# A change to a kernel

A Trainium2 kernel in raw Bass. Each change is traced through the code before it is run; then its result is given, and at the end why.

## The inputs

From the reference program:

~~~python
D_MODEL = 1024
BATCH = 1
SEQ = 256
DEPTH = 2
N_MIXERS = 2
N_POOL_GROUPS = 4
POOL_GROUP = D_MODEL // N_POOL_GROUPS
POOL_WINDOWS = (2, 4, 8, 16)
N_HEADS = 16
QK_NOPE = 64
QK_ROPE = 32
V_HEAD = 64
Q_LORA = D_MODEL // 4
KV_LORA = D_MODEL // 8
ROPE_THETA = 10000.0
D_FF = 11 * D_MODEL // 4
Q_BLOCK = 128
EPS = 1e-6
N_MOD = 9
N_POOL_LAYERS = (DEPTH + 1) // 2
N_MLA_LAYERS = DEPTH // 2
ATTN_SCALE = (QK_NOPE + QK_ROPE) ** -0.5
DEPTH_2 = 1
N_HEADS_A = 8
N_KV_HEADS_A = 2
HEAD_DIM_A = 64
IDX_HEADS = 8
IDX_DIM = 64
TOPK_MAX = 256
CONV_CH = 512
CONV_WIDTH = 31
N_MEM = 256
MEM_HEADS = 4
MEM_HEAD_DIM = 128
N_BRANCHES = 3
N_GROUPS = 4
EXPERTS_PER_GROUP = 8
N_EXPERTS = N_GROUPS * EXPERTS_PER_GROUP
TOP_K_INNER = 2
D_FF_EXPERT = 256
IN_COLS = sum(SPLIT_SIZES)
_drawn_inputs = setup_inputs
def setup_inputs(seed=0):
    out = dict(first_inputs(seed))
    for name, value in second_inputs(seed + 1).items():
        if name != "x":
            out[name + "_2"] = value
    return out
def setup_inputs(seed=0):
    import zlib
    import numpy as np
    out = dict(_drawn_inputs(seed))
    spreads = {}
    factors = {'pool_b': 2.883,
     'mla_q_norm': 4.269,
     'g_mix_2': 3.305,
     'b_gate_2': 8.0,
     'g_qa_2': 8.0,
     'g_ka_2': 8.0,
     'g_idx_k_2': 5.437,
     'conv_b_2': 8.0,
     'ln_g_2': 15.05,
     'ln_b_2': 37.712,
     'g_mem_2': 8.0,
     'g_qm_2': 8.0,
     'g_km_2': 8.0,
     'b_rg_2': 64.0,
     'b_re_2': 58.167,
     'g_ffn_2': 7.681}
    for name, (base, spread) in spreads.items():
        noise = np.random.default_rng([zlib.crc32(name.encode()), seed]).standard_normal(out[name].shape)
        drawn = base * np.exp(spread * noise) if base else spread * noise
        out[name] = __import__('jax').numpy.asarray(drawn.astype(out[name].dtype))
    for name, factor in factors.items():
        out[name] = (out[name] * factor).astype(out[name].dtype)
    return out
~~~

## The kernel

This version passes the check below. Parts that the changes do not touch are left out, as marked.

~~~python
from contextlib import ExitStack
import numpy as np
import concourse.bass as bass
from concourse import mybir
F32 = mybir.dt.float32
F32R = mybir.dt.float32r
I32 = mybir.dt.int32
AF = mybir.ActivationFunctionType
ALU = mybir.AluOpType
AX_X = mybir.AxisListType.X
P = 128
T = 2
S = 256
D = 1024
# ... lines 15 to 29 left out
CONVW = 31
# ... lines 31 to 46 left out
    def put(self, *name):
        self.n += 1
        if name:
            self.same(*name)
        return 1
# ... lines 52 to 71 left out
        self.later, self.rate, self.after = Later(), 1.5, None
        self.holder = {}
    def wait_ge(self, sem, value):
        if value > self.top.get(sem.name, 0):
            self.e.wait_ge(sem, value)
            self.top[sem.name] = value
    def own(self):
        self.wait_ge(self.sem, self.values.n)
# ... lines 80 to 82 left out
        if bank in self.holder:
# ... lines 84 to 176 left out
def build(nc, I, out_ap):
    ctx = ExitStack()
    with ctx:
# ... lines 180 to 183 left out
        pe_done, act_done, dve_done = sem("pe_done"), sem("act_done"), sem("dve_done")
        tp, ta, tv = Values(), Values(), Values()
        PS = ctx.enter_context(nc.psum_tensor("banks", [P, 8, 512], F32))
        PB = [PS[:, i, :] for i in range(8)]
# ... lines 188 to 190 left out
        ident = sb("ident", [P, P])
# ... lines 192 to 195 left out
        G = [Gs[:, i, :] for i in range(3)]
# ... lines 197 to 202 left out
        full = sb("full", [P, 2, 512])
# ... lines 204 to 207 left out
        st = sb("st", [P, 278])
# ... lines 209 to 221 left out
        def ypsum2(t):
            return PS[:, 2 * t:2 * t + 2, :].rearrange("p a b -> p (a b)")
# ... lines 224 to 236 left out
        xn = Arena()(T, D)
        xf = xn.rearrange("p a b -> p (a b)")
        XN_END = T * D
        dgx = [xn[:, 0, t * P:(t + 1) * P] for t in range(T)]
# ... lines 241 to 245 left out
        stk0, stk1, stk2 = G[2][0:8, 256:384], G[2][0:96, 0:128], G[2][0:48, 128:256]
# ... lines 247 to 258 left out
        rc = A(4, S)
        pbb, psr = A(256), A(256)
        psb = A(D)
        mrow = xn
        A = Arena(XN_END)
        lat = xf[:, 0:832].rearrange("p (a b) -> p a b", b=416)
        qr = A(T, 1536)
        kr = A(T, 1536)
        vr = A(T, 1024)
        cqT = xf[:, 1024:1536].rearrange("p (a b) -> p a b", b=S)
        ckT = xf[:, 1536:1792]
        ropeC = A(2, T, 16)
        qk = [wide_bufs[0], wide_bufs[1]]
        pr4 = [wide_bufs[2], A(512)]
        tmp4 = [full[:, 0, :], full[:, 1, :]]
        pT4 = [G[0][:, 0:512], G[0][:, 512:1024]]
        krv = kr.rearrange("p t (h d) -> p t h d", d=96)
        qrv = qr.rearrange("p t (h d) -> p t h d", d=96)
        A = Arena(XN_END)
        QK = A(T, 19, 64)
        V = A(T, 128)
        QM_AT = A.at
        QM = A(T, 4, 128)
        wi = A(T, 8)
        gqk = A(3, 64)
        gqm = A(2, 128)
        rp32 = A(2, T, 32)
        cw = A(4, CONVW)
        uT = A(4, 286)
        mask = A(T, S)
        score = A(T, S)
        pr6 = [wide_bufs[2], adab[:, :]]
        ga = A(2, T, 512)
        om = xf[:, 0:1024].rearrange("p (t n) -> p t n", t=T)
        ca = xf[:, 1024:2048].rearrange("p (t n) -> p t n", t=T)
        gm = [G[1].rearrange("p (t n) -> p t n", t=T), ca]
        gc = QK.rearrange("p t a b -> p (t a b)")[:, 0:2048].rearrange("p (c t n) -> p c t n", c=2, t=T)
        yc = G[0].rearrange("p (k n) -> p k n", n=S)
        ht = G[2]
        pT6 = [ht[:, 0:512], ht[:, 512:1024]]
        KM, VM = kvm[:, 0, :, :], kvm[:, 1, :, :]
        KMv = KM.rearrange("p t (h d) -> p t h d", d=P)
        cwr = om[0:CONVW, 0, :]
        dg = [v[:, t, h * P:(h + 1) * P] for v in (mask, score) for t in range(T) for h in range(2)]
        grow = ht
        A = Arena(XN_END)
        hf = A(KD, S)
        lg = A(T, 36)
        sm_ = A(T, 128)
        A = Arena(QM_AT)
        wr = A(KD, 36)
        rbias = A(36)
        tie = A(8)
        tri = A(2, P)
        iota = A(P)
        sel = [A(T, P) for _ in range(2)]
        share = [A(8) for _ in range(2)]
        xo = A(T, D)
        gx = xn
        chunks, units, main_chunks = plan(I)
        main_units = sum(2 for c in chunks[:main_chunks] if c[4])
        kv_units = [u for u, un in enumerate(units) if chunks[un[0]][0] == ("kv",)]
        k_end, v_end = kv_units[4], kv_units[7] + 1
        unit_of = {}
        for u, (m, h, kk, n) in enumerate(units):
            unit_of[m, h] = u
        ring = [sem(f"ring{i}") for i in range(NRAW)]
        ada_ring = [sem(f"ada_ring{i}") for i in range(NADA)]
        landed, fills = [], [0] * NRAW
        for m, c in enumerate(chunks):
            fills[m % NRAW] += 16 * len(c[1])
            landed.append(fills[m % NRAW])
        def take_unit(eng, key):
            u = eng.unit_at
            m, h, kk, n = units[u]
            assert chunks[m][0][:len(key)] == key, (chunks[m][0], key)
            assert m == eng.chunk_at, (m, eng.chunk_at, key)
            eng.unit_at += 1
            eng.chunk_at += h
            return u, kk, n
        def take_raw(eng, key):
            m = eng.chunk_at
            k, pieces, kk, n, conv = chunks[m]
            assert k[:len(key)] == key and not conv, (k, key)
            eng.chunk_at += 1
            return m, raw[m % NRAW][:, 0:kk * n].rearrange("p (k n) -> p k n", n=n)
        def stream(sp, lo, hi):
# ... lines 346 to 361 left out
        def split_high(act, upto):
            while may_split(act, upto):
# ... lines 364 to 369 left out
                act.e.activation(uh[r][:, 0:w], raw[m % NRAW][:, h * w:(h + 1) * w], AF.Copy).then_inc(
# ... lines 371 to 419 left out
        def tile_products(pe, u, kk, n, k, t, lhi, llo, ready, banks, s0, s1, cols=None):
# ... lines 421 to 437 left out
        def linear(pe, key, K, lhi, llo, ready, banks, first=True, last=True, mid=None, tiles=T, done=None,
                   by_tile=False, mid_k=None):
# ... lines 440 to 457 left out
        def linear_by_tile(pe, key, held, k0, K, lhi, llo, ready, banks, begin=True, mid=None, done=None,
                           mid_at=None):
# ... lines 460 to 481 left out
        def keep_busy(pe, b, n):
            pe.take(b)
            pe.wait_ge(loaded("ident"), 16)
            pe.wait_ge(loaded("sum4"), 16)
            for _ in range(n):
                pe.e.matmul(PB[b][:, 0:P], ident[:, :], sum4[:, :], start=True, stop=True)
# ... lines 488 to 492 left out
        def ada_parts_pe(pe, a, b):
# ... lines 494 to 496 left out
            pe.wait_ge(loaded("ident"), 16)
            pe.wait_ge(loaded("ada_b"), 16)
            pe.take(b)
            pe.e.matmul(PB[b][0:32, :], ident[0:36, r:r + 1].to_broadcast([36, 32]), adab[0:36, :],
# ... lines 501 to 515 left out
        def ada_copy_act(act, a, b, buf):
            act.wait_ge(pe_done, tp("ada_p", a))
            act.own()
            act.e.activation(buf, PB[b], AF.Copy).then_inc(act_done, ta.put("ada_c", a))
# ... lines 520 to 535 left out
        def ada_end_dve(dve, a, b):
# ... lines 537 to 539 left out
            if kind == 2:
                g = G[s % 3][:, half * 512:half * 512 + 512]
                dve.wait_ge(loaded(f"G{s}"), 16)
# ... lines 543 to 573 left out
        def ada_sums_dve(dve, a):
# ... lines 575 to 593 left out
            dve.wait_ge(loaded("ident"), 16)
            dve.wait_ge(loaded("ada_b"), 16)
            dve.own()
            dve.e.scalar_tensor_tensor(buf[0:36, :], adab[0:36, :], ident[0:36, r:r + 1], buf[0:36, :], ALU.mult,
# ... lines 598 to 629 left out
        def squares_act(act, dst, src, *name, junk=full[:, :, :].rearrange("p a b -> p (a b)")):
            act.own()
            act.e.activation(junk, src, AF.Square, accum_out=dst).then_inc(act_done, ta.put(*name))
        def diag_act(act, q, wait_x, **kw):
            for t in range(T):
                wait_x(t)
                squares_act(act, st[:, 4 + t:5 + t], x[:, t, :], "xsq", q, t, **kw)
            rstd_act(act, ("diag", q), st[:, 4:6], D)
        def diag_dve(dve, q):
# ... lines 639 to 641 left out
            for t in range(T):
                dve.e.tensor_scalar(dgx[t], ident[:, :], st[:, 6 + t:7 + t], None, ALU.mult).then_inc(
                    dve_done, tv.put("dg", q, t))
        def turn_pe(pe, q, K, src, ready, bk=(4, 5, 6, 7), diag=False, last=("tl",), by=None, groups=None):
            ready()
            pe.wait_ge(loaded("ident"), 16)
            for g in range(K // 2) if groups is None else groups:
                b = bk[g % len(bk)]
                pe.take(b)
                for k in range(2):
                    for t in range(T):
# ... lines 653 to 655 left out
                        else:
                            mm = pe.e.transpose(o, src(t, 2 * g + k), ident[:, :])
# ... lines 658 to 662 left out
        def full_parts(g):
            return full[:, g % 2, :].rearrange("p (k n) -> p k n", n=S)
        def plain_act(act, q, K, dst, bk=(4, 5, 6, 7), groups=None):
            for g in range(K // 2) if groups is None else groups:
                act.wait_ge(pe_done, tp("T", q, g))
                act.e.activation(dst[:, 2 * g:2 * g + 2, :], bank_parts(bk[g % len(bk)]), AF.Copy).then_inc(
# ... lines 669 to 675 left out
        def scaled_act(act, q, K, dst, groups=None, ahead=1):
            for g in range(K // 2) if groups is None else groups:
                act.wait_ge(dve_done, tv("tf", q, g))
                act.e.activation(dst[:, 2 * g:2 * g + 2, :], full_parts(g), AF.Copy).then_inc(
# ... lines 680 to 685 left out
        def scaled_dve(dve, q, K, dst_h, dst_l, scale, bias, bk=(4, 5, 6, 7), groups=None, ahead=0):
            for g in range(K // 2) if groups is None else groups:
                dve.wait_ge(pe_done, tp("T", q, g))
                dve.own()
                for k in range(2):
                    tf = dve.e.tensor_scalar(full_parts(g)[:, k, :], bank_parts(bk[g % len(bk)])[:, k, :], scale(2 * g + k),
# ... lines 692 to 703 left out
        def pre_pe(pe, s):
            pe.later.flush()
            if s:
                turn_pe(pe, s, KD, lambda t, k: x[:, t, k * P:(k + 1) * P],
                        lambda: pe.wait_ge(dve_done, tv("dg", s, 1)), bk=turn_banks(s), diag=True, last=("tf",))
# ... lines 709 to 723 left out
        def post_act(act, s, *name):
# ... lines 725 to 727 left out
            squares_act(act, st[:, 4:5], ypsum2(0), "sq", s, 0)
            act.wait_ge(dve_done, tv("mul", s, 1))
            squares_act(act, st[:, 5:6], ypsum2(1), "sq", s, 1)
            rstd_act(act, ("post", s), st[:, 4:6], D)
        def post_dve(dve, s, weight, *name):
            dve.wait_ge(pe_done, tp(*name))
            dve.own()
            dve.e.tensor_tensor(xn[:, 1, :], ypsum2(1), G[s % 3], ALU.mult).then_inc(dve_done, tv.put("mul", s, 1))
            dve.wait_ge(act_done, ta("sq", s, 0))
            dve.e.tensor_tensor(xn[:, 0, :], ypsum2(0), G[s % 3], ALU.mult).then_inc(dve_done, tv.put("mul", s, 0))
            dve.wait_ge(act_done, ta("sq", s, 1))
            update_dve(dve, s, weight)
        def update_dve(dve, s, weight):
            rstd_dve(dve, ("post", s), st[:, 6:8], st[:, 4:6], D, weight)
            dve.own()
            for t in range(T):
                dve.e.scalar_tensor_tensor(x[:, t, :], xn[:, t, :], st[:, 6 + t:7 + t], x[:, t, :], ALU.mult,
                                           ALU.add).then_inc(dve_done, tv.put("x", s, t))
        def modulated(q):
            return lambda k: ab[:, q, 0, k:k + 1], lambda k: ab[:, q, 1, k:k + 1]
        def edge_frees(pe, s):
            for t in range(T):
                for b in YB[t]:
                    pe.frees(b, dve_done, tv, "x", s, t)
        def y_frees(pe, *name):
            for t in range(T):
                for b in YB[t]:
                    pe.frees(b, dve_done, tv, *name)
        y_junk = AR[:, XN_END:XN_END + D]
        EDGE_BANKS = (4, 5, 6, 7)
        def edge_part(t, g):
            return full[:, g // 2, (g % 2) * 256:(g % 2) * 256 + 256].rearrange("p (k n) -> p k n", n=P)
        def edge_columns(buf, t, g):
            return buf[:, 2 * g:2 * g + 2, t * P:(t + 1) * P]
        def edge_turn_pe(pe, q, t):
            pe.wait_ge(dve_done, tv("dg", q, t))
            for g in range(4):
                b = EDGE_BANKS[g]
                pe.take(b)
                for k in (2 * g, 2 * g + 1):
                    mm = pe.e.matmul(PB[b][:, (k % 2) * P:(k % 2 + 1) * P], x[:, t, k * P:(k + 1) * P], dgx[t],
                                     start=True, stop=True)
                mm.then_inc(pe_done, tp.put("T", q, t, g))
                pe.frees(b, dve_done, tv, "tf", q, t, g)
        def edge_ready(pe, q):
            return lambda k, t: pe.wait_ge(dve_done, tv("tl", q, t, k // 2))
        def edge_pe(pe, s, q, key, banks, done):
            keep_busy(pe, EDGE_BANKS[3], 16)
            edge_turn_pe(pe, q, 0)
            linear_by_tile(pe, key, 4, 0, KD, lh, ll, edge_ready(pe, q), banks,
                           mid=lambda: edge_turn_pe(pe, q, 1), mid_at=3, done=done)
        def edge_act(act, s, q, key, silu, more=True):
            def high(t, g):
                act.wait_ge(dve_done, tv("tf", q, t, g))
                act.e.activation(edge_columns(hh, t, g), edge_part(t, g), AF.Copy).then_inc(
                    act_done, ta.put("th", q, t, g))
            def x_root(t):
                rstd_act(act, ("diag", q, t), st[:, 104 + t:105 + t], D, o=2 + t)
            act.wait_ge(loaded("sum4"), 16)
            act.e.activation(st[:, 258:259], sum4[:, 0:1], AF.Sqrt).then_inc(act_done, ta.put())
            for t in range(T):
# ... lines 789 to 797 stand in the diff
            act.wait_ge(dve_done, tv("x", s, 1))
            squares_act(act, st[:, 105:106], x[:, 1, :], junk=xn[:, 1, :])
            x_root(1)
            for t in range(T):
                for g in range(2 - 2 * t, 4):
                    high(t, g)
                if t == 0 and silu:
                    silu_table_act(act)
            held_act(act, key, 4)
            if more:
                split_high(act, act.unit_at + NUNIT - 2)
        def edge_dve(dve, s, q, key, weight, scale, bias, more=True):
            def scaled(t, g):
                b = EDGE_BANKS[g]
                dve.wait_ge(pe_done, tp("T", q, t, g))
                dve.own()
                for k in (2 * g, 2 * g + 1):
                    dve.e.tensor_scalar(edge_part(t, g)[:, k % 2, :], PB[b][:, (k % 2) * P:(k % 2 + 1) * P], scale(k),
                                        bias(k), ALU.mult, ALU.add).then_inc(dve_done, tv.put())
                tv.same("tf", q, t, g)
            def low(t, g):
                dve.wait_ge(act_done, ta("th", q, t, g))
                dve.e.tensor_tensor(edge_columns(hl, t, g), edge_part(t, g), edge_columns(hh, t, g).bitcast(F32),
                                    ALU.subtract).then_inc(dve_done, tv.put("tl", q, t, g))
            def update(t):
                dve.own()
                dve.e.scalar_tensor_tensor(x[:, t, :], xn[:, t, :], st[:, 102 + t:103 + t], x[:, t, :], ALU.mult,
                                           ALU.add).then_inc(dve_done, tv.put("x", s, t))
            def x_rstd(t):
                rstd_dve(dve, ("diag", q, t), st[:, 106 + t:107 + t], st[:, 104 + t:105 + t], D, o=2 + t)
                dve.own()
# ... lines 829 to 836 stand in the diff
            y_gain(0)
            y_rstd(0)
            update(0)
            y_gain(1)
            x_rstd(0)
            y_rstd(1)
            scaled(0, 0)
            scaled(0, 1)
            low(0, 0)
            update(1)
            low(0, 1)
            scaled(0, 2)
            scaled(0, 3)
            low(0, 2)
            x_rstd(1)
            low(0, 3)
            split_low(dve, dve.unit_at + 3)
            scaled(1, 0)
            scaled(1, 1)
            low(1, 0)
            scaled(1, 2)
            low(1, 1)
            scaled(1, 3)
            low(1, 2)
            low(1, 3)
            held_dve(dve, key, 4)
            if more:
                split_low(dve, dve.unit_at + NUNIT - 2)
        def up_banks(b):
            return AB if b else (YB[0][0], YB[0][1])
        def ffn_pe(pe, q, nb, up, down, ready, between, tail=None, begun=False, edge=False):
            def spread(b):
                pe.wait_ge(dve_done, tv("ug", q, b, 1))
                pe.take(6)
                for f in range(2):
                    for t in range(T):
                        mm = pe.e.transpose(PB[6][:, f * S + t * P:f * S + (t + 1) * P],
                                            ug[b % 2][:, t, f * P:(f + 1) * P], ident[:, :])
                mm.then_inc(pe_done, tp.put("gT", q, b))
                pe.frees(6, dve_done, tv, "gl", q, b)
            def outp(b, mid=None):
# ... lines 878 to 924 left out
        def ffn_act(act, q, nb, up, down, between, tail=None, begun=False, edge=False):
            def spread(b):
# ... lines 927 to 929 left out
                act.e.activation(gT_h[b % 2][:, :, :], PB[6][:, :].rearrange("p (a b) -> p a b", b=S),
                                 AF.Copy).then_inc(act_done, ta.put("gh", q, b))
# ... lines 932 to 1042 left out
        START_BUFS = [full[:, 0, :]] + wide_bufs
        x_junk = AR[:, XN_END + 2 * D:XN_END + 3 * D]
        def start_pe(pe):
            pe.wait_ge(loaded("ident"), 16)
            pe.wait_ge(loaded("c"), 16)
            pe.e.transpose(PB[7][:, 0:8], stk0, ident[0:8, 0:8]).then_inc(pe_done, tp.put("cT"))
            pe.wait_ge(loaded("norm_g"), 16)
            pe.e.transpose(PB[6][:, 0:96], stk1, ident[0:96, 0:96])
# ... lines 1051 to 1055 left out
            def turn(groups):
                turn_pe(pe, 0, KD, lambda t, k: x[:, t, k * P:(k + 1) * P],
                        lambda: pe.wait_ge(dve_done, tv("dg", 0, 1)), diag=True, last=("tf",), groups=groups)
# ... lines 1059 to 1061 left out
            pe.e.transpose(PB[6][:, 128:128 + NSMALL], stk2[0:NSMALL, :], ident[0:NSMALL, 0:NSMALL]).then_inc(
# ... lines 1063 to 1082 left out
        def start_act(act):
            act.wait_ge(pe_done, tp("cT"))
            act.e.activation(sc[:, :], PB[7][:, 0:8], AF.Silu).then_inc(act_done, ta.put("sc"))
            diag_act(act, 0, lambda t: act.wait_ge(loaded(f"x{t}"), 16), junk=x_junk)
# ... lines 1087 to 1104 left out
        def start_dve(dve):
# ... lines 1106 to 1108 left out
            dve.wait_ge(loaded("ident"), 16)
# ... lines 1110 to 1128 left out
        def mem_norm_act(act):
            yield 0.5
            act.wait_ge(loaded("mem"), 16)
            squares_act(act, st[:, 8:9], mrow[:, 0, :], junk=mem_junk)
            yield 0.5
            squares_act(act, st[:, 9:10], mrow[:, 1, :], "memsq", junk=mem_junk)
# ... lines 1135 to 1161 left out
        def kv_pe(pe):
# ... lines 1163 to 1167 left out
            turn_pe(pe, 1, KD, lambda t, k: x[:, t, k * P:(k + 1) * P], lambda: pe.wait_ge(dve_done, tv("dg", 1, 1)),
# ... lines 1169 to 1177 left out
        def kv_act(act):
# ... lines 1179 to 1183 left out
            for t in range(T):
                act.e.activation(KM[:, t, :], PB[4 + t], AF.Copy).then_inc(act_done, ta.put("k", t))
# ... lines 1186 to 1191 left out
            for g in range(4):
                act.wait_ge(pe_done, tp("T", 1, g))
                for k in range(2):
                    kk = 2 * g + k
                    act.e.activation(hp[:, kk, 8:264], bank_parts(g)[:, k, :], AF.Identity, bias=ab[:, 1, 1, kk:kk + 1],
                                     scale=ab[:, 1, 0, kk:kk + 1]).then_inc(act_done, ta.put())
# ... lines 1198 to 1202 left out
        def v_act(act):
            units_act(act, ("kv",), KD)
            act.wait_ge(pe_done, tp("v"))
            for t in range(T):
                act.e.activation(VM[:, t, :], PB[4 + t], AF.Copy).then_inc(act_done, ta.put("v", t))
# ... lines 1208 to 1229 left out
        def pool_pe(pe, m, w):
            pe.wait_ge(dve_done, tv("pb"))
            for g in range(4):
                for t in range(T):
# ... lines 1234 to 1236 left out
                    pe.e.matmul(PB[b][:, (g % 2) * 256:(g % 2) * 256 + 256], ident[0:4, g:g + 1].to_broadcast([4, P]),
# ... lines 1238 to 1295 left out
        class Heads:
            def __init__(self, q, nh, hd, vd, q_row, k_row, kshare, v_row, o_row, scale, pr, pT, weight, masked=False,
# ... lines 1298 to 1301 left out
                self.scale, self.pr, self.pT, self.masked = scale, pr, pT, masked
# ... lines 1303 to 1311 left out
        def heads_pe(pe, A, ready):
            q, hd, vd = A.q, A.hd, A.vd
            def zero(h):
                ready(h)
                pe.take(6)
                for t in range(T if A.fresh(h) else 0):
                    pe.e.transpose(PB[6][0:hd, S + t * P:S + (t + 1) * P], A.k_row(h // A.kshare, t), ident[:, :])
                for t in range(T):
                    mm = pe.e.transpose(PB[6][0:hd, t * P:(t + 1) * P], A.q_row(h, t), ident[:, :])
                mm.then_inc(pe_done, tp.put("qkT", q, h))
                pe.frees(6, act_done, ta, "qk", q, h)
            def one(h):
# ... lines 1324 to 1329 left out
                mm.then_inc(pe_done, tp.put("score", q, h))
# ... lines 1331 to 1334 left out
            def two(h):
# ... lines 1336 to 1338 left out
                for n, (c, t) in enumerate(A.pairs):
                    c0 = A.scores(t).start + c * P
                    mm = pe.e.transpose(PB[7][:, n * P:(n + 1) * P], A.pr[i][:, c0:c0 + P], ident[:, :])
# ... lines 1342 to 1369 left out
        def heads_act(act, A):
            q, hd = A.q, A.hd
            for h in range(A.nh + 3):
                yield A.weight
                if h < A.nh:
                    act.wait_ge(pe_done, tp("qkT", q, h))
                    if h >= 2:
                        act.wait_ge(pe_done, tp("score", q, h - 2))
                    w = 2 * S if A.fresh(h) else S
                    act.e.activation(qk[h % 2][0:hd, 0:w], PB[6][0:hd, 0:w], AF.Copy).then_inc(
                        act_done, ta.put("qk", q, h))
                if 1 <= h <= A.nh:
# ... lines 1382 to 1386 left out
                    for t in range(T):
                        src = full[:, i, A.scores(t)] if A.masked else PB[AB[i]][:, A.scores(t)]
                        scale = A.scale if A.rows is None else A.rows(k)[:, t:t + 1]
                        act.e.activation(A.pr[i][:, A.scores(t)], src, AF.Exp, bias=A.m2[i][:, t:t + 1],
                                         scale=scale, accum_out=A.sums[:, 2 * k + t:2 * k + t + 1]).then_inc(
                            act_done, ta.put())
                    ta.same("exp", q, k)
                if 2 <= h <= A.nh + 1:
# ... lines 1395 to 1399 left out
                    act.e.activation(A.pT[k % 2][:, 0:w], PB[7][:, 0:w], AF.Copy).then_inc(
                        act_done, ta.put("pT", q, k))
            yield 1.2
        def heads_dve(dve, A, extra=None):
            q, vd = A.q, A.vd
            for h in range(A.nh + 3):
                yield A.weight
                if 1 <= h <= A.nh:
# ... lines 1408 to 1410 left out
                    dve.wait_ge(pe_done, tp("score", q, k))
                    if A.masked:
                        dve.own()
                        dve.e.tensor_tensor(full[:, i, P:2 * S], PB[AB[i]][:, P:2 * S], seen(mask), ALU.add).then_inc(
                            dve_done, tv.put("sm", q, k))
                        dve.own()
                        for t in range(T):
                            dve.e.tensor_reduce(A.m2[i][:, t:t + 1], full[:, i, A.scores(t)], AX_X, ALU.max).then_inc(
# ... lines 1419 to 1423 left out
                    if A.rows is None:
                        neg = dve.e.tensor_scalar(A.m2[i], A.m2[i], -A.scale, None, ALU.mult)
# ... lines 1426 to 1442 left out
        MLA = Heads("mla", 16, 96, 64, lambda h, t: qrv[:, t, h, :], lambda h, t: krv[:, t, h, :], 1,
                    lambda c, h: vr[:, c, h * 64:(h + 1) * 64],
                    lambda t: xn[:, t, :].rearrange("p (h d) -> p h d", d=64), 96 ** -0.5, pr4, pT4, 1.6)
# ... lines 1446 to 1452 left out
        def xn_part(t, k):
            return xn[:, t, k * P:(k + 1) * P]
        def mla_pe(pe):
# ... lines 1456 to 1459 left out
            for t in range(T):
                pe.wait_ge(dve_done, tv("lat", t))
                for k in LAT_ORDER:
# ... lines 1463 to 1465 left out
                    mm = pe.e.transpose(PB[b][:, t * P:(t + 1) * P], lat[:, t, k * P:(k + 1) * P],
                                        ident[:, :])
# ... lines 1468 to 1514 left out
        def mla_act(act):
            edge_act(act, 3, 4, ("mi",), silu=False, more=False)
            for t in range(T):
                act.wait_ge(dve_done, tv("lat", t))
                for c, (a, n) in enumerate(LAT):
                    act.own()
                    act.e.activation(full[:, t, a:a + n], lat[:, t, a:a + n], AF.Square, scale=n ** -0.5,
                                     accum_out=st[:, 10 + 2 * t + c:11 + 2 * t + c]).then_inc(act_done, ta.put())
                rstd_act(act, ("lat", t), st[:, 10 + 2 * t:12 + 2 * t], 1, 2 * t)
            for n, nm in enumerate(("mla_w_uk", "mla_w_uv")):
                skip_raw(act, (nm,))
                for c in range(2):
                    for t in range(T):
# ... lines 1528 to 1530 left out
                        if n == 0:
                            kc = act.e.activation(krv[:, t, 8 * c:8 * c + 8, 0:64],
                                                  src.rearrange("p (h d) -> p h d", d=64), AF.Copy,
                                                  scale=lat_root(t, 1))
                        else:
                            kc = act.e.activation(vr[:, t, c * 512:(c + 1) * 512], src, AF.Copy, scale=lat_root(t, 1))
# ... lines 1537 to 1542 left out
            for c in (0, 2):
                for t in range(T):
                    act.wait_ge(pe_done, tp("q", t, c))
                    act.e.activation(qr[:, t, c * 512:(c + 1) * 512], PB[QB[t][c]], AF.Copy,
                                     scale=lat_root(t, 0)).then_inc(act_done, ta.put("q", t, c))
# ... lines 1548 to 1613 left out
        NORMS = {"ki": (lambda t: QK[:, t, 10:11, :], 1, 64, in_two(ht), st[:, 20:22], st[:, 22:24], 1.0),
                 "qa": (lambda t: QK[:, t, 0:10, :], 10, 64, (G[0], G[1]), st[:, 20:40], qa_rr, 0.125),
                 "qm": (lambda t: QM[:, t, :, :], 4, 128, in_two(G[0]), st[:, 108:116], qm_rr, 128 ** -0.5),
# ... lines 1617 to 1708 left out
        def index_pe(pe):
            def turn(h):
                for t in range(T):
                    pe.wait_ge(dve_done, tv("rope", "ki" if h < 0 else "qi", 1))
                    pe.take(6)
                    mm = pe.e.transpose(PB[6][0:64, t * P:(t + 1) * P], QK[:, t, 11 + h if h >= 0 else 10, :], ident[:, :])
# ... lines 1715 to 1733 left out
        def index_act(act):
            def turned(h):
# ... lines 1736 to 1738 left out
                act.e.activation(pr6[0][0:64, 0:S] if h < 0 else qk[h % 2][0:64, 0:S], PB[6][0:64, 0:S],
                                 AF.Copy).then_inc(act_done, ta.put("ix", h))
            def relu(h):
# ... lines 1742 to 1746 left out
                act.e.activation(pT6[h % 2][:, P:2 * S], PB[AB[h % 2]][:, P:2 * S], AF.Relu, scale=0.125).then_inc(
# ... lines 1748 to 1756 left out
        def index_dve(dve):
            yield 0.0
            yield 1.05
            for h in range(8):
# ... lines 1761 to 1764 left out
                for t in range(T):
                    o, v = score[:, t, KEYS[t]], rl[:, t, KEYS[t]]
# ... lines 1767 to 1772 left out
        def index_rest_dve(dve):
            yield INDEX_REST[0]
            sc_, mk = seen(score), seen(mask)
            dve.wait_ge(loaded("cap"), 16)
            dve.own()
            dve.e.tensor_tensor(sc_, sc_, mk, ALU.min).then_inc(dve_done, tv.put())
            for r in range(8):
                for t in range(T):
                    yield INDEX_REST[1 + t]
                    m8, v = st[:, 260 + 8 * t:268 + 8 * t], score[:, t, KEYS[t]]
                    dve.own()
                    dve.e.max(m8, v).then_inc(dve_done, tv.put())
                    dve.own()
                    dve.e.match_replace(v, m8, v, MARK).then_inc(dve_done, tv.put())
            yield INDEX_REST[-1]
            dve.own()
            dve.e.tensor_scalar(sc_, sc_, MARK, None, ALU.is_equal).then_inc(dve_done, tv.put())
            dve.own()
            dve.e.scalar_tensor_tensor(mk, mk, 0.0, sc_, ALU.is_gt, ALU.mult).then_inc(dve_done, tv.put())
            dve.own()
            dve.e.tensor_scalar(mk, mk, -1.0, -NEG, ALU.add, ALU.mult).then_inc(dve_done, tv.put("mask"))
        DVE_TAPS = [(k, j) for j in range(CONVW - PE_TAPS) for k in range(4)]
        PE_LIST = [(k, j) for j in range(CONVW - PE_TAPS, CONVW) for k in range(4)]
        class Taps:
            def __init__(self, todo):
                self.todo, self.n = todo, 0
            def some(self, n):
                for _ in range(min(n, len(self.todo) - self.n)):
                    self.n += 1
                    yield self.n - 1, self.todo[self.n - 1]
        def taps_dve(dve, taps, n):
            for i, (k, j) in taps.some(n):
                y, u, w = yc[:, k, :], uT[:, k, j:j + S], cw[:, k, j:j + 1]
                dve.wait_ge(act_done, ta("uT", 2))
                dve.own()
                if j == 0:
                    tap = dve.e.tensor_scalar(y, u, w, col("conv_b_2", k), ALU.mult, ALU.add)
                else:
                    tap = dve.e.scalar_tensor_tensor(y, u, w, y, ALU.mult, ALU.add)
                tap.then_inc(dve_done, tv.put("tap", k, j))
        def taps_act(act, taps, n):
            for i, (k, j) in taps.some(n):
                act.wait_ge(dve_done, tv("o", "qa", 1, 0))
                if i >= 8:
                    act.wait_ge(pe_done, tp("tap", i - 8))
                act.e.activation(dg[i % 8], ident[:, :], AF.Copy, scale=cw[:, k, j:j + 1]).then_inc(
                    act_done, ta.put("dg", i))
        def taps_pe(pe, taps, n):
            for i, (k, j) in taps.some(n):
                pe.wait_ge(act_done, ta("dg", i))
                for t in range(T):
                    if i == 0:
                        pe.take(6 + t)
                    mm = pe.e.matmul(PB[6 + t][:, k * P:(k + 1) * P], uT[:, k, j + t * P:j + (t + 1) * P], dg[i % 8],
                                     start=(i == 0), stop=False)
                mm.then_inc(pe_done, tp.put("tap", i))
        gsel, gbias = gb[:, 512:518], gb[:, 0:512]
        def gate_rows_dve(dve):
            low = gb[32:38, 0:512]
            dve.wait_ge(loaded("b_gate"), 32)
            dve.e.memset(gb[:, 0:518].bitcast(F32), 0.0).then_inc(dve_done, tv.put())
            dve.own()
            dve.e.tensor_tensor(gsel[0:38, :], ident[0:38, 0:6], ident[0:38, 32:38], ALU.add).then_inc(
                dve_done, tv.put())
            dve.e.tensor_copy(gbias[0:6, :], adab[0:6, :]).then_inc(dve_done, tv.put())
            dve.e.tensor_copy(low, adab[32:38, :]).then_inc(dve_done, tv.put())
            dve.own()
            dve.e.tensor_tensor(gbias[32:38, :], adab[32:38, :], low.bitcast(F32), ALU.subtract).then_inc(
                dve_done, tv.put("gb"))
        def gates_pe(pe, g, c, mid=None):
            j = 2 * g + c
            pe.wait_ge(dve_done, tv("gb"))
            for b in PAIRS[0]:
                pe.take(b)
                pe.e.matmul(PB[b], gsel[:, j:j + 1].to_broadcast([P, P]), gbias, start=True, stop=False)
            linear(pe, ("gt",), KD, lh, ll, edge_ready(pe, "mix"), [[b] for b in PAIRS[0]], first=False, mid=mid,
                   done=("gate", g, c), by_tile=True)
            for t, b in enumerate(PAIRS[0]):
                pe.frees(b, act_done, ta, "gate", g, c, t)
        def gates_act(act, g, c, mid=None):
            def leave():
                for t, b in enumerate(PAIRS[0]):
                    act.wait_ge(pe_done, tp("gate", g, c, t))
                    act.e.activation(gate_place(g, c, t), PB[b], AF.Copy).then_inc(act_done, ta.put("gate", g, c, t))
            units_act(act, ("gt",), KD, mid=mid, end=leave)
        def sigmoid_act(act, g):
            for c in range(2):
                act.own()
                v = gate_place(g, c, slice(0, T))
                act.e.activation(v, v, AF.Sigmoid).then_inc(act_done, ta.put("sigmoid", g, c))
        BRANCH_BANKS = {0: [[1, 1], [3, 3]], 2: YB, 1: [[4, 6], [5, 7]]}
        WO_BANKS = [[4, 0], [5, 1]]
        GA_BANKS = (0, 1, 2, 3)
        OA_BANKS = (0, 2)
        lnh, lnl = hh[:, 4:8, :], hl[:, 4:8, :]
        def branch_pe(pe, g, lhi, llo, ready, mids={}):
            got = [take_unit(pe, ("br",)) for _ in range(4)]
# ... lines 1870 to 1898 left out
        def mix_pe(pe):
# ... lines 1900 to 1902 left out
            def conv_turn():
                pe.wait_ge(loaded("conv_w"), 16)
                pe.take(7)
                for k in range(4):
                    mm = pe.e.transpose(PB[7][:, k * 32:k * 32 + CONVW], cwr[:, k * P:(k + 1) * P],
                                        ident[0:CONVW, 0:CONVW])
                mm.then_inc(pe_done, tp.put("cwT"))
                pe.frees(7, dve_done, tv, "cw")
                pe.wait_ge(dve_done, tv("u", 1))
                for k0, b in ((0, 5), (2, 6)):
                    pe.take(b)
                    for k in range(2):
                        for t in range(T):
                            mm = pe.e.transpose(PB[b][:, k * S + t * P:k * S + (t + 1) * P],
                                                ca[:, t, (k0 + k) * P:(k0 + k + 1) * P], ident[:, :])
                    mm.then_inc(pe_done, tp.put("uT", k0))
                    pe.frees(b, act_done, ta, "uT", k0)
# ... lines 1920 to 1946 left out
            taps = Taps(PE_LIST)
            taps_pe(pe, taps, 8)
            turn_pe(pe, "om", 4, om_part, lambda: pe.wait_ge(dve_done, tv("o", "qm", 1, 0)))
            taps_pe(pe, taps, 999)
            for k in range(4):
                pe.wait_ge(dve_done, tv("tap", k, CONVW - PE_TAPS - 1))
                for t in range(T):
                    mm = pe.e.matmul(PB[6 + t][:, k * P:(k + 1) * P], yc[:, k, t * P:(t + 1) * P], ident[:, :],
# ... lines 1955 to 1985 left out
        def mix_act(act):
            def conv_turned():
                for k0, b in ((0, 5), (2, 6)):
                    act.wait_ge(pe_done, tp("uT", k0))
                    act.wait_ge(dve_done, tv("u0"))
                    act.e.activation(uT[:, k0:k0 + 2, 30:286], bank_parts(b), AF.Copy).then_inc(
                        act_done, ta.put("uT", k0))
            for n, (nm, _, _) in enumerate(PROJ):
# ... lines 1994 to 1998 left out
                for t in range(T):
                    if n == 0:
                        act.wait_ge(pe_done, tp("pj", nm, t))
                    src = PB[PAIRS[n % 2][t]]
                    if nm == "ki":
                        act.e.activation(QK[:, t, 10, :], src[:, 0:64], AF.Copy).then_inc(act_done, ta.put())
                        out = act.e.activation(wi[:, t, :], src[:, 64:72], AF.Copy, scale=8 ** -0.5)
                    elif nm == "qi":
                        out = act.e.activation(QK[:, t, 11:19, :], f64(src), AF.Copy)
                    elif nm == "ca":
                        out = act.e.activation(ca[:, t, :], src, AF.Copy)
                    elif nm == "cg":
                        out = act.e.activation(full[:, t, :], src, AF.Sigmoid)
                    elif nm == "q":
                        out = act.e.activation(QK[:, t, 0:8, :], f64(src), AF.Copy)
                    elif nm == "kv":
                        act.e.activation(QK[:, t, 8:10, :], f64(src[:, 0:128]), AF.Copy).then_inc(act_done, ta.put())
                        out = act.e.activation(V[:, t, :], src[:, 128:256], AF.Copy)
                    else:
                        out = act.e.activation(QM[:, t, :, :], src.rearrange("p (h d) -> p h d", d=128), AF.Copy)
                    out.then_inc(act_done, ta.put("pj", nm, t))
                if nm == "ki":
                    act.later.add(norm_act(act, "ki", lambda: None))
                    act.later.add(idle(*KI_STEPS, 1.15, 1.15))
                elif nm == "qi":
                    act.later.add(idle(2.6, 2.6))
                    act.later.add(index_act(act))
                    act.later.add(idle(*INDEX_REST))
                elif nm == "kv":
                    act.later.add(norm_act(act, "qa", lambda: None))
                    act.later.add(squares_steps_act(act, "qm", lambda: None))
                    act.later.add(idle(*QA_STEPS, 3.0, 3.0))
                    act.later.add(root_step_act(act, "qm"))
                    act.later.add(heads_act(act, QA), "qa")
            for g, c in GATES[:5]:
                gates_act(act, g, c, conv_turned if (g, c) == (0, 0) else None)
            act.later.flush("qa")
            sigmoid_act(act, 0)
            act.later.add(heads_act(act, QMEM), "qm")
            gates_act(act, *GATES[5], mid=lambda: plain_act(act, "oa", 4, bh, bk=OA_BANKS))
            held_act(act, ("br",), 4)
            act.later.flush("qm")
            ta.same("ht")
            taps = Taps(PE_LIST)
            taps_act(act, taps, 8)
            split_high(act, act.unit_at + 3)
            plain_act(act, "om", 4, bh)
            taps_act(act, taps, 999)
            held_act(act, ("br",), 4, 2)
            sigmoid_act(act, 2)
            act.wait_ge(dve_done, tv("ss", "ln"))
            rstd_act(act, "ln", st[:, 50:52], 1)
            silu_table_act(act)
            for g in range(2):
                act.wait_ge(pe_done, tp("T", "ln", g))
                for k in range(2):
                    act.e.activation(full_parts(g)[:, k, :], bank_parts(4 + g)[:, k, :], AF.Silu,
                                     bias=col("ln_b_2", 2 * g + k), scale=col("ln_g_2", 2 * g + k)).then_inc(
                        act_done, ta.put())
                ta.same("lnf", "ln", g)
                act.own()
                act.e.activation(lnh[:, 2 * g:2 * g + 2, :], full_parts(g), AF.Copy).then_inc(
                    act_done, ta.put("th", "ln", g))
            split_high(act, act.unit_at + 3)
            sigmoid_act(act, 1)
            held_act(act, ("br",), 4, 2)
            plain_act(act, "ga", KD, hh, bk=GA_BANKS, groups=(0, 1))
            units_act(act, ("wo",), KD - 2, mid=lambda: plain_act(act, "ga", KD, hh, bk=GA_BANKS, groups=(2, 3)),
                      mid_k=2)
            held_act(act, ("wo",), 2, 4)
        def mix_dve(dve):
            taps = Taps(DVE_TAPS)
            def conv_weights():
                dve.wait_ge(pe_done, tp("cwT"))
                dve.e.tensor_copy(cw, PB[7][:, 0:128].rearrange("p (k j) -> p k j", j=32)[:, :, 0:CONVW]).then_inc(
                    dve_done, tv.put("cw"))
            for n, (nm, _, _) in enumerate(PROJ):
                if n == 0:
                    edge_dve(dve, 5, "mix", ("pj",), 0.5, lambda k: col("g_mix_2", k), lambda k: 0.0)
                    dve.e.memset(uT[:, :, 0:30], 0.0).then_inc(dve_done, tv.put("u0"))
                else:
                    units_dve(dve, ("pj",), KD)
                if nm == "ki":
                    dve.later.add(norm_dve(dve, "ki"))
                    dve.later.add(ki_normed_dve(dve))
                    dve.later.add(rope_steps_dve(dve, "ki", 10, 1, lambda: None))
                elif nm == "qi":
# ... lines 2086 to 2088 left out
                elif nm == "cg":
                    for t in range(T):
                        dve.wait_ge(act_done, ta("pj", "cg", t))
                        dve.e.tensor_tensor(ca[:, t, :], ca[:, t, :], full[:, t, :], ALU.mult).then_inc(
                            dve_done, tv.put("u", t))
                elif nm == "kv":
# ... lines 2095 to 2099 left out
                    dve.later.add(heads_dve(dve, QA, lambda: taps_dve(dve, taps, 4)), "qa")
# ... lines 2101 to 2103 left out
            dve.later.add(heads_dve(dve, QMEM, lambda: taps_dve(dve, taps, 4)), "qm")
# ... lines 2105 to 2114 left out
            taps_dve(dve, taps, 6)
            split_low(dve, dve.unit_at + 3)
            plain_dve(dve, "om", 4, bh, bl)
            taps_dve(dve, taps, 999)
# ... lines 2119 to 2185 left out
        def hf_turn_pe(pe, t):
            for q in range(2):
# ... lines 2188 to 2190 left out
                for k in range(4):
                    mm = pe.e.transpose(PB[b][:, k * P:(k + 1) * P], x[:, t, (4 * q + k) * P:(4 * q + k + 1) * P],
                                        ident[:, :])
# ... lines 2194 to 2237 left out
        def route_act(act):
            act.e.activation(st[:, 258:259], sum4[:, 0:1], AF.Sqrt).then_inc(act_done, ta.put())
            for t in range(T):
                act.wait_ge(dve_done, tv("x", 6, t))
                squares_act(act, st[:, 4 + t:5 + t], x[:, t, :], "xsq", "moe", t)
                if t == 0:
                    act.wait_ge(pe_done, tp("T", "hf", 0, 1))
                    act.e.activation(hf_part(0, 1), hf_bank(0, 1), AF.Copy).then_inc(act_done, ta.put("hf", 0, 1))
# ... lines 2246 to 2349 left out
        def back_pe(pe, g, b=7):
# ... lines 2351 to 2353 left out
            for t in range(T):
                pe.e.transpose(PB[b][:, t * P:(t + 1) * P], sel[g % 2][:, t, :], ident[:, :])
# ... lines 2356 to 2360 left out
        def back_act(act, g, b=7):
# ... lines 2362 to 2365 left out
            act.e.activation(selT[g % 2], PB[b][:, 0:S], AF.Copy).then_inc(act_done, ta.put())
            act.e.activation(share[g % 2], PB[b][:, S:264], AF.Copy).then_inc(act_done, ta.put("back", g))
# ... lines 2368 to 2376 left out
        def gathered_act(act, g, q, b=7):
# ... lines 2378 to 2380 left out
            act.e.activation(GH[g % 2][:, 4 * q:4 * q + 4, :], PB[b].rearrange("p (k n) -> p k n", n=P),
                             AF.Copy).then_inc(act_done, ta.put("high", g, q))
# ... lines 2383 to 2420 left out
        def y_act(act, g, h):
# ... lines 2422 to 2424 left out
            act.e.activation(y_high(g, h), as_high(PB[2 * (g % 2) + h], y_high(g, h)), AF.Copy).then_inc(
# ... lines 2426 to 2450 left out
        def experts_pe(pe):
            def spread(b):
# ... lines 2453 to 2455 left out
                for f in range(2):
                    mm = pe.e.transpose(PB[6][:, f * P:(f + 1) * P], upart[i][:, f * P:(f + 1) * P], ident[:, :])
# ... lines 2458 to 2505 left out
        def experts_act(act):
            def spread(b):
# ... lines 2508 to 2510 left out
                act.e.activation(gT_h[b % 2][:, :, 0:P], PB[6][:, 0:256].rearrange("p (a b) -> p a b", b=P),
                                 AF.Copy).then_inc(act_done, ta.put("ueh", b))
# ... lines 2513 to 2594 left out
        def dense_dve(dve):
# ... lines 2596 to 2599 left out
            for t in range(T):
                dve.e.tensor_tensor(x[:, t, :], x[:, t, :], ypsum2(t), ALU.add).then_inc(
# ... lines 2602 to 2660 left out
        def gpsimd(e):
# ... lines 2662 to 2664 left out
            def gate_norm(s):
                load(f"G{s}", G[s % 3], I["norm_g"][s // 3, 2 * (s % 3) + 1:2 * (s % 3) + 2, :].to_broadcast([P, D]))
# ... lines 2667 to 2707 left out
            load("cap", mask, I["cap_c"].rearrange("p (t n) -> p t n", n=S))
# ... lines 2709 to 2723 left out
        def sync(e):
            sp = Engine(e, None, None, 0)
            sp.e.dma_start(stk0, I["c"].rearrange("a (k p) -> (a k) p", p=P)).then_inc(loaded("c"), 16)
            sp.e.dma_start(ident[:, :], I["ident_c"]).then_inc(loaded("ident"), 16)
# ... lines 2728 to 2793 left out
~~~

## The check

Each version is built for the chip and then run in the instruction-level simulator with its race detector on. The run must end, and the outputs must be finite and agree with the reference within bounds. A version can fail by a data race, a semaphore race, a deadlock, NaN or inf, wrong values, a read of memory that it has not written, or a refusal by the build. The simulator fills memory that was never written with NaN and refuses most reads of bytes that still belong to an earlier tile.

## Change 1, to the kernel above

~~~diff
--- before.py
+++ after.py
@@ -789,9 +789,10 @@
                 act.wait_ge(pe_done, tp("y", s, t))
                 squares_act(act, st[:, 100 + t:101 + t], ypsum2(t), "sq", s, t, junk=y_junk)
                 rstd_act(act, ("post", s, t), st[:, 100 + t:101 + t], D, o=t)
-            act.wait_ge(dve_done, tv("x", s, 0))
-            squares_act(act, st[:, 104:105], x[:, 0, :], junk=xn[:, 0, :])
-            x_root(0)
+                if t == 0:
+                    act.wait_ge(dve_done, tv("x", s, 0))
+                    squares_act(act, st[:, 104:105], x[:, 0, :], junk=xn[:, 0, :])
+                    x_root(0)
             high(0, 0)
             high(0, 1)
             split_high(act, act.unit_at + 3)
@@ -829,8 +830,7 @@
                 dve.e.tensor_scalar(dgx[t], ident[:, :], st[:, 106 + t:107 + t], None, ALU.mult).then_inc(
                     dve_done, tv.put("dg", q, t))
             def y_gain(t):
-                dve.wait_ge(act_done, ta("sq", s, t))
-                dve.own()
+                dve.wait_ge(pe_done, tp("y", s, t))
                 dve.e.tensor_tensor(xn[:, t, :], ypsum2(t), G[s % 3], ALU.mult).then_inc(dve_done, tv.put())
             def y_rstd(t):
                 rstd_dve(dve, ("post", s, t), st[:, 102 + t:103 + t], st[:, 100 + t:101 + t], D, weight, o=t)
~~~

### Trace

1. The diff by hunk.
- Hunk 1 (`edge_act`): the wait on `tv("x", s, 0)`, the square of `x[:, 0, :]` into `st[:, 104:105]` with junk `xn[:, 0, :]`, and `x_root(0)` move into the `t` loop under `t == 0`. They now precede tile 1's `tp("y", s, 1)` wait and its square. Touches `act_done`, `dve_done`.
- Hunk 2 (`y_gain` in `edge_dve`): `dve.wait_ge(act_done, ta("sq", s, t))` and `dve.own()` are replaced by `dve.wait_ge(pe_done, tp("y", s, t))`. Touches `xn[:, t, :]`, `ypsum2(t)`, `G[s % 3]`.

2. The banks. `ypsum2(t)` is `PS[:, 2 * t:2 * t + 2, :]`: banks 0 and 1 for t = 0, banks 2 and 3 for t = 1, all 128 partitions, 1024 fp32 columns. ScalarE reads them in `squares_act(act, st[:, 100 + t:101 + t], ypsum2(t), "sq", s, t, junk=y_junk)`. VectorE reads them in `tensor_tensor(xn[:, t, :], ypsum2(t), G[s % 3], ALU.mult)`. One PSUM input on VectorE is legal.

3. Tile 0, before the change. ScalarE waits on `tp("y", s, 0)`, squares, and increments `act_done` as `("sq", s, 0)`. `y_gain(0)` waited for that value, so the two reads of banks 0 and 1 were serial.

4. Tile 0, after the change. Does anything still order the two reads?
- ScalarE: the Sqrt into `st[:, 258:259]`, `wait_ge(pe_done, tp("y", s, 0))`, `act.own()` (its own semaphore only), then the read of banks 0 and 1. No wait on `dve_done` stands before it; the first is `tv("x", s, 0)`, afterwards.
- VectorE: `y_gain(0)` is the first instruction of `edge_dve`. It waits on the same `pe_done` value and reads the same banks.
- Could an earlier VectorE wait already cover `("sq", s, 0)`? The removed line was the only printed use of that name in `edge_dve`. `y_rstd(0)`, which consumes the root, comes after the multiply. The code between the FFN's end and the edge is left out and is not assumed to supply an order.

One TensorE increment releases both engines onto banks 0 and 1, all four quadrants. The Trainium skill, "PSUM — Partial Sum Buffer", states that two different engines on one bank and quadrant at once collide, a ScalarE read against a VectorE read included, and that colliding readers get wrong data. The passing `post_dve` keeps these pairs apart explicitly: `ta("sq", s, 0)` before its read of `ypsum2(0)`, and `tv("mul", s, 1)` before ScalarE's read of `ypsum2(1)`. The changed `y_gain(0)` has neither line: an unordered bank conflict.

5. Tile 1. VectorE runs `y_gain(0)`, `y_rstd(0)`, `update(0)`, `y_gain(1)`. ScalarE waits for `("x", s, 0)` from `update(0)`, squares `x[:, 0, :]`, runs `x_root(0)`, then reads banks 2 and 3. `y_gain(1)` waits only on `tp("y", s, 1)`, and ScalarE's wait covers `update(0)`, one instruction short of `y_gain(1)`. In typical timing the square of `x` delays ScalarE so the reads may miss each other, but no semaphore orders them. This second pair is met later.

6. The removed `dve.own()`. In `y_gain(0)` it ordered the write of `xn[:, 0, :]` behind earlier VectorE work. `dgx[t]` aliases `xn[:, 0, t * P:(t + 1) * P]` and was written by VectorE earlier, then read by TensorE matmuls that precede `("y", s, 0)`; those matmuls complete in program order, so the `pe_done` wait covers that chain. The writer of the final values in `G[s % 3]` is in left-out lines. `update(t)` opens with its own `dve.own()`, which orders its read of `xn[:, t, :]` behind `y_gain(t)`.

7. The moved junk write into `xn[:, 0, :]`. It follows `tv("x", s, 0)`, so `update(0)` has finished reading that row. `dgx[0]` is written in `x_rstd(0)` after `rstd_dve` on `("diag", q, 0)`, whose body is left out, and `x_root(0)` still directly follows the square. `y_gain(1)` writes `xn[:, 1, :]`, a disjoint row.

8. Deadlock? ScalarE now needs `("x", s, 0)` before square 1. That needs `y_gain(0)` (TensorE only), `y_rstd(0)` (ScalarE's `("post", s, 0)` root, issued before the wait) and `update(0)`. `x_rstd(0)` needs `x_root(0)`, `y_rstd(1)` needs the `("post", s, 1)` root, which precedes `high(0, 0)`. Every dependency points backwards, and no cycle forms.

9. Weighing. No deadlock, no new operand, no unwritten read appears. The missing order on banks 0 and 1 in step 4 holds on every schedule and comes at the first edge; tile 1's pair follows. The remaining doubt is whether the detector reports a read against a read. The run is expected to stop on a PSUM bank conflict between the square and `y_gain(0)`.

Verdict before the run: it fails with a data race (chance of passing: 17 in 100).

### Result

The version failed with a data race.

~~~text
PsumBankConflict: PSUM bank conflict (core 0): Activation READ(banks) and the earlier DVE READ(banks) both use PSUM bank 0, partitions 0-31, and nothing orders them: the earlier instruction is DVE instruction #518 and engine Activation is only synchronized with DVE instructions through #516.
Prior Instruction I-14308 : DVE TensorTensor wait:S[pe_done]>=217 out=[dt.float32@arena_set:[[10816, 128], [1, 1024]]] in=[dt.float32@banks_set:[[4096, 128], [1, 1024]], dt.float32@Gs_set+2048:[[3072, 128], [1, 1024]]] op=AluOpType.mult  update:S[dve_done]++1
Current Instruction I-10761 : ACT Activation wait:S[act_done]>=263 out=[dt.float32@arena_set+2048:[[10816, 128], [1, 1024]], dt.float32@st_set+100:[[278, 128], [1, 1]]] in=[dt.float32@banks_set:[[4096, 128], [1, 1024]], 0, 1, 0] func=ActivationFunctionType.Square  update:S[act_done]++1
~~~

## Trying a fix

Step 4 found this: DVE #518, released by `pe_done` 217, is `y_gain(0)`; Activation, synchronized through #516, waits on its own `act_done` 263 before the square of bank 0. Step 5's pair matches. Making each square wait for its multiply keeps the early multiply.

~~~diff
--- before.py
+++ after.py
@@ -788,4 +788,5 @@
             for t in range(T):
                 act.wait_ge(pe_done, tp("y", s, t))
+                act.wait_ge(dve_done, tv("yg", s, t))
                 squares_act(act, st[:, 100 + t:101 + t], ypsum2(t), "sq", s, t, junk=y_junk)
                 rstd_act(act, ("post", s, t), st[:, 100 + t:101 + t], D, o=t)
@@ -832,5 +833,5 @@
             def y_gain(t):
                 dve.wait_ge(pe_done, tp("y", s, t))
-                dve.e.tensor_tensor(xn[:, t, :], ypsum2(t), G[s % 3], ALU.mult).then_inc(dve_done, tv.put())
+                dve.e.tensor_tensor(xn[:, t, :], ypsum2(t), G[s % 3], ALU.mult).then_inc(dve_done, tv.put("yg", s, t))
             def y_rstd(t):
                 rstd_dve(dve, ("post", s, t), st[:, 102 + t:103 + t], st[:, 100 + t:101 + t], D, weight, o=t)
~~~

The named count orders each square after the multiply on its banks. No cycle forms: `y_gain(0)` needs only TensorE, and `y_gain(1)` needs tile 0's root, which ScalarE issues before it waits for tile 1. `update(t)` still follows both reads before the banks are freed. No counts are added. The remaining risk is the removed `dve.own()`, if a left-out VectorE write of `G[s % 3]` is not covered by the `pe_done` wait; that looks unlikely. Chance of passing: 86 in 100.

The patched version passed the check.

The run confirms that ordering each pair of reads clears the check, and that the check raises nothing over the removed `dve.own()`; the patched version was not run on a chip. The patch cures the fault. `y_gain` keeps its early start on `tp("y", s, t)`; ScalarE's square gives up its own, since it now waits for the multiply on both tiles. That no cycle forms rested partly on left-out bodies such as `rstd_dve`. No other printed place needs mending: `post_dve` has its waits.

## Why change 1 failed

The Trainium skill, "PSUM — Partial Sum Buffer", decides the case: two engines must not access one bank and quadrant at once, even when both read. That page measured an error status and wrong read data for this pairing, so on a chip this kernel could compute from wrong data whenever the reads overlap (not run). Before the change, the wait on `ta("sq", s, t)` in `y_gain` kept both tiles' reads serial.

The trace in hindsight. Step 4 decided it. The first result settles step 9's doubt: the detector reports a read against a read. It also settles step 4's gap over left-out code, since no earlier wait there orders the pair. Steps 6, 7 and 8 rested partly on left-out lines: the writer of `G[s % 3]` and the bodies of `rstd_act` and `rstd_dve`. The patched version keeps both the moved square and the removal of `dve.own()`, and its pass agrees with those steps. Step 5's conflict on banks 2 and 3 was never reported by itself, because the first run stopped before it and the patch orders both tiles.

To carry over. When a wait between two readers of a PSUM result is replaced by a wait on the producing matmul, check that ScalarE and VectorE are still ordered against each other for every bank they share. Any two accesses to one bank and quadrant by different engines, two reads included, need an order between them that semaphores give, directly or through a chain of waits.
